# A change to a kernel

A Trainium2 kernel in raw Bass for eight cores. Each change is traced through the code before it is run; then its result is given, and at the end why.

## The inputs

From the reference program:

~~~python
D_MODEL = 1024
BATCH = 8
SEQ = 4096
DEPTH = 2
PLE_DIM = 256
N_MIXERS = 2
N_GLA_LAYERS = (DEPTH + 1) // 2
N_SWA_LAYERS = DEPTH // 2
GLA_HEADS = 4
GLA_DK = D_MODEL // 2 // GLA_HEADS
GLA_DV = D_MODEL // GLA_HEADS
GLA_LOWRANK = 16
GLA_TAU = 16.0
GLA_CHUNK = 64
GLA_IN_COLS = 2 * GLA_HEADS * GLA_DK + 2 * GLA_HEADS * GLA_DV + GLA_LOWRANK
SWA_HEAD_DIM = 64
SWA_Q_HEADS = D_MODEL // SWA_HEAD_DIM
SWA_KV_HEADS = 4
SWA_WINDOW = 128
SWA_BLOCK = 128
SWA_IN_COLS = (SWA_Q_HEADS + 2 * SWA_KV_HEADS) * SWA_HEAD_DIM
D_FF = 4 * D_MODEL
DEEPNORM_ALPHA = (2.0 * DEPTH) ** 0.25
DEEPNORM_BETA = (8.0 * DEPTH) ** -0.25
LN_EPS = 1e-5
RMS_EPS = 1e-5
kernel_name = 'hybrid_gla_swa_sink_deepnorm'
def setup_inputs(seed: int = 0) -> dict:
    key = jax.random.key(seed)
    ks = jax.random.split(key, 22)
    nrm = jax.random.normal
    f32 = jnp.float32
    D = D_MODEL
    x = nrm(ks[0], (BATCH, SEQ, D), f32)
    p = nrm(ks[1], (DEPTH, BATCH, SEQ, PLE_DIM), f32)
    gla_w_in = nrm(ks[2], (N_GLA_LAYERS, D, GLA_IN_COLS), f32) * D ** -0.5
    gla_w_gk_up = nrm(ks[3], (N_GLA_LAYERS, GLA_LOWRANK, GLA_HEADS * GLA_DK), f32) * GLA_LOWRANK ** -0.5
    gla_b_gk = 0.1 * nrm(ks[4], (N_GLA_LAYERS, GLA_HEADS * GLA_DK), f32)
    gla_norm_g = 1.0 + 0.02 * nrm(ks[5], (N_GLA_LAYERS, GLA_DV), f32)
    gla_w_out = nrm(ks[6], (N_GLA_LAYERS, GLA_HEADS * GLA_DV, D), f32) * (GLA_HEADS * GLA_DV) ** -0.5 * DEEPNORM_BETA
    swa_w_qkv = nrm(ks[7], (N_SWA_LAYERS, D, SWA_IN_COLS), f32) * D ** -0.5
    swa_b_qkv = 0.02 * nrm(ks[8], (N_SWA_LAYERS, SWA_IN_COLS), f32)
    swa_sinks = 0.5 * nrm(ks[9], (N_SWA_LAYERS, SWA_Q_HEADS), f32)
    swa_w_out = nrm(ks[10], (N_SWA_LAYERS, SWA_Q_HEADS * SWA_HEAD_DIM, D), f32) * (SWA_Q_HEADS * SWA_HEAD_DIM) ** -0.5 * DEEPNORM_BETA
    swa_b_out = 0.02 * nrm(ks[11], (N_SWA_LAYERS, D), f32)
    mlp_w_up = nrm(ks[12], (DEPTH, D, D_FF), f32) * D ** -0.5
    mlp_w_down = nrm(ks[13], (DEPTH, D_FF, D), f32) * D_FF ** -0.5 * DEEPNORM_BETA
    ln1_g = 1.0 + 0.02 * nrm(ks[14], (DEPTH, D), f32)
    ln1_b = 0.02 * nrm(ks[15], (DEPTH, D), f32)
    ln2_g = 1.0 + 0.02 * nrm(ks[16], (DEPTH, D), f32)
    ln2_b = 0.02 * nrm(ks[17], (DEPTH, D), f32)
    ple_w_proj = nrm(ks[18], (DEPTH, PLE_DIM, D), f32) * PLE_DIM ** -0.5
    ple_w_gate = nrm(ks[19], (DEPTH, D, D), f32) * D ** -0.5
    ple_b_gate = 0.02 * nrm(ks[20], (DEPTH, D), f32)
    return {'x': x, 'p': p,
            'gla_w_in': gla_w_in, 'gla_w_gk_up': gla_w_gk_up, 'gla_b_gk': gla_b_gk,
            'gla_norm_g': gla_norm_g, 'gla_w_out': gla_w_out,
            'swa_w_qkv': swa_w_qkv, 'swa_b_qkv': swa_b_qkv, 'swa_sinks': swa_sinks,
            'swa_w_out': swa_w_out, 'swa_b_out': swa_b_out,
            'mlp_w_up': mlp_w_up, 'mlp_w_down': mlp_w_down,
            'ln1_g': ln1_g, 'ln1_b': ln1_b, 'ln2_g': ln2_g, 'ln2_b': ln2_b,
            'ple_w_proj': ple_w_proj, 'ple_w_gate': ple_w_gate, 'ple_b_gate': ple_b_gate}
~~~

## The kernel

This version passes the check below. Parts that the changes do not touch are left out, as marked.

~~~python
from contextlib import ExitStack
import numpy as np
import concourse.bass as bass
import concourse.mybir as mybir
from concourse.bass_utils import run_bass_kernel_spmd
F32 = mybir.dt.float32
BF16 = mybir.dt.bfloat16
AF = mybir.ActivationFunctionType
ALU = mybir.AluOpType
ENGS = ["pe", "dve", "act", "pool", "sp"]
D = 1024
SEQ = 4096
NB = 8
G = 512
NT = G // 128
UW = 4096
ALPHA = float((2.0 * 2) ** 0.25)
LN_EPS = 1e-5
RMS_EPS = 1e-5
GLA_TAU = 16.0
# ... lines 21 to 26 stand in the diff
    count = [0]
    def __init__(self):
        self.i = None
# ... lines 30 to 38 stand in the diff
        self.writes = tuple(r.name if isinstance(r, Bank) else r for r in writes)
        self.dma_key = dma_key
# ... lines 41 to 46 stand in the diff
        self.ready = None
        self.rank = 0
        self.seq = 0
        self.token = None
        self.signal = False
        self.clock = None
        self.waits = None
        self.t0 = 0.0
        self.t1 = 0.0
class Until:
    def __init__(self, ready):
        self.ready = ready
# ... lines 59 to 65 stand in the diff
        self.ops = {e: [] for e in ENGS}
        self.last_w = {}
        self.readers = {}
        self.order = []
        self.free = {e: 0.0 for e in ENGS}
        self.dma_free = 0.0
        self.bank_free = {b: 0.0 for b in range(nbanks)}
        self.bank_users = {b: [] for b in range(nbanks)}
# ... lines 74 to 79 stand in the diff
                o.deps[id(w)] = w
            if r.startswith("ps"):
                for rd in self.readers.get(r, ()):
                    o.soft[id(rd)] = rd
        for r in o.writes:
            w = self.last_w.get(r)
            if w is not None:
                o.deps[id(w)] = w
            for rd in self.readers.get(r, ()):
                o.deps[id(rd)] = rd
        for r in o.reads:
            self.readers.setdefault(r, []).append(o)
        for r in o.writes:
            self.last_w[r] = o
# ... lines 94 to 96 left out
    def dep_time(self, o, eng):
        t = 0.0
        for ds in (o.deps, o.soft):
            for d in ds.values():
                e = d.t1 + (0.0 if d.eng == eng and d.dma_key is None else self.HOP)
# ... lines 102 to 104 left out
    def start_of(self, o):
        if o.ready is None:
            for ds in (o.deps, o.soft):
                for d in ds.values():
                    if not d.done:
                        return None
            for d in o.after:
                if not d.done:
                    return None
            o.ready = [(f, self.dep_time(o, f[0])) for f in o.forms]
        bank_t = 0.0
        if o.fill:
            if len(self.bank_free) < len(o.fill):
                return None
            bank_t = sorted(self.bank_free.values())[len(o.fill) - 1] + self.HOP
        best = None
        for f, t in o.ready:
            s = max(t, bank_t, self.free[f[0]])
            if best is None or s + f[2] < best[0]:
                best = (s + f[2], s, f)
        o.eng, o.fn, o.cost = best[2]
        return best[1]
    def commit(self, o, t0):
        for b in o.fill:
            i = min(self.bank_free, key=lambda k: (self.bank_free[k], k))
            del self.bank_free[i]
            b.i = i
            for u in self.bank_users[i]:
                o.deps[id(u)] = u
            self.bank_users[i] = []
        o.t0 = t0
        if o.dma_key is not None:
            self.free[o.eng] = t0 + 0.06
            self.dma_free = max(self.dma_free, t0) + o.cost / self.DMA_RATE
            o.t1 = self.dma_free + self.DMA_LAT
        else:
            self.free[o.eng] = t0 + o.cost
# ... lines 142 to 147 stand in the diff
                if u is not None:
                    us[id(u)] = u
            self.bank_users[b.i] = list(us.values())
        self.ops[o.eng].append(o)
        self.order.append(o)
    def op(self, eng, fn, reads=(), writes=(), cost=0.2, dma_key=None):
        o = Op([(eng, fn, cost)], reads, writes, dma_key)
        self.name(o)
        self.commit(o, self.start_of(o))
        return o
    def add(self, gen, rank, early=0.0):
        self.streams.append([rank, gen, None, [], early, False])
    def run(self):
        while True:
            moved = True
            while moved:
                moved = False
                for s in self.streams:
                    while not s[5] and len(s[3]) < self.WINDOW:
                        if s[2] is None:
# ... lines 168 to 173 left out
                        if isinstance(rq, Until):
                            if not rq.ready():
                                break
                        else:
                            self.name(rq)
                            s[3].append(rq)
# ... lines 180 to 182 left out
            for s in self.streams:
                behind = False
                for o in s[3]:
# ... lines 186 to 192 left out
                    key = (t, o.rank, s[0], o.seq)
# ... lines 194 to 202 left out
    def plan(self):
        for o in self.order:
            deps = dict(o.deps)
# ... lines 206 to 212 left out
        for o in self.order:
            if o.dma_key is not None:
                key = "d_" + str(o.dma_key)
                counts[key] = counts.get(key, 0) + 16
                o.token = (key, counts[key])
            elif o.signal:
                key = "e_" + o.eng
# ... lines 220 to 255 left out
    def emit_engine(self, eng, h, sems):
        for o in self.ops[eng]:
# ... lines 258 to 260 left out
            if o.token is not None:
                k, v = o.token
                ins.then_inc(sems[k], 16 if o.dma_key is not None else 1)
class Ring:
    def __init__(self, name, slots, units):
        self.name = name
        self.slots = slots
        self.units = units
        self.loaded = 0
        self.taken = 0
        self.used = set()
# ... lines 272 to 296 left out
L0_N = 26
L1_UNITS = dict(q=0, kv=2, wo=3, up=5, dn=13, gt=21)
L1_N = 23
UNITS = (L0_UNITS, L1_UNITS)
NU = L0_N + L1_N
# ... lines 302 to 304 left out
def prep_shared(inp):
# ... lines 306 to 321 left out
    wpj = np.stack([_tm(f(inp["ple_w_proj"][l]), 512) for l in range(2)])
# ... lines 323 to 336 left out
    for l in range(2):
        for nm in ("ln1_g", "ln1_b", "ln2_g", "ln2_b"):
            cols.append(f(inp[nm][l]).reshape(8, 128).T)
    small = np.ascontiguousarray(np.concatenate(cols, axis=1))
    assert small.shape[1] == SM_W, small.shape
    bgr = np.ascontiguousarray(f(inp["ple_b_gate"]))
    return dict(ws=ws, wpj=wpj, lnr=lnr, bor=bor, wgl=wgl, wgu=wgu, small=small, bgr=bgr)
def prep_core(x, p):
    T = x.shape[0]
    ng = T // G
    xt = np.ascontiguousarray(x.reshape(ng, G, 8, 128).transpose(0, 3, 2, 1)).reshape(ng, 128, 8 * G)
    pt = np.ascontiguousarray(p.reshape(2, ng, G, 2, 128).transpose(0, 1, 4, 3, 2)).reshape(2, ng, 128, 2 * G)
    return dict(x=np.ascontiguousarray(x), xt=xt, pt=pt)
def job_of(j):
    return (j // 4) * 2 + (j % 2), (j // 2) % 2
def build_nc(n_groups=8):
    T = n_groups * G
    NJ = 2 * n_groups
    nc = bass.Bass("TRN2", target_bir_lowering=False, dynamic_dma_scratch_size=8192)
    x_d = nc.dram_tensor("x", [T, D], F32, kind="ExternalInput").ap()
    xt_d = nc.dram_tensor("xt", [n_groups, 128, 8 * G], F32, kind="ExternalInput").ap()
    pt_d = nc.dram_tensor("pt", [2, n_groups, 128, 2 * G], F32, kind="ExternalInput").ap()
    ws_d = nc.dram_tensor("ws", [NU, 128, UW], F32, kind="ExternalInput").ap()
    wpj_d = nc.dram_tensor("wpj", [2, 128, 2048], F32, kind="ExternalInput").ap()
    lnr_d = nc.dram_tensor("lnr", [4, 128, 2 * D], F32, kind="ExternalInput").ap()
    bor_d = nc.dram_tensor("bor", [128, D], F32, kind="ExternalInput").ap()
    wgl_d = nc.dram_tensor("wgl", [128, 128], F32, kind="ExternalInput").ap()
    wgu_d = nc.dram_tensor("wgu", [16, 512], F32, kind="ExternalInput").ap()
    sm_d = nc.dram_tensor("small", [128, SM_W], F32, kind="ExternalInput").ap()
# ... lines 366 to 371 stand in the diff
    with st:
        def sb(name, shape, dt):
            return st.enter_context(nc.sbuf_tensor(name, shape, dt))
        h_tok = [sb(f"h{c}", [128, NT, D], F32) for c in range(2)]
        xT = [sb(f"xT{c}", [128, 8, G], BF16) for c in range(2)]
        hid = sb("hid", [128, 32, G], BF16)
        mring = [sb(f"mring{i}", [128, UW], BF16) for i in range(3)]
        sring = [sb(f"sring{i}", [128, UW], BF16) for i in range(3)]
        NAR = 33
        ar = sb("ar", [128, NAR * 512], BF16)
        fbuf = [sb(f"fbuf{i}", [128, G], F32) for i in range(4)]
        tmpa = [sb(f"tmpa{i}", [128, G], F32) for i in range(2)]
        lnr = sb("lnr_sb", [128, 2, D], F32)
        xnb = sb("xnb", [128, NT, D], BF16)
        S_f = sb("S_f", [128, 4, 256], F32)
        S_b = [sb(f"S_b{i}", [128, 4, 256], BF16) for i in range(2)]
        pT = sb("pT", [128, 2, G], BF16)
        wpj = sb("wpj_sb", [128, 2048], BF16)
# ... lines 390 to 397 left out
        rmask = sb("rmask", [128, G], BF16)
        nbgk = sb("nbgk", [128, 4], F32)
        esink = sb("esink", [128, 8], F32)
        mv = [sb(f"mv{c}", [128, NT, 2], F32) for c in range(2)]
        bst = [sb(f"bst{c}", [128, NT, 12], F32) for c in range(2)]
        lnv = [sb(f"lnv{c}", [128, NT], F32) for c in range(2)]
        rstd = [sb(f"rstd{c}", [128, NT], F32) for c in range(2)]
        nmr = [sb(f"nmr{c}", [128, NT], F32) for c in range(2)]
        ebl = sb("ebl", [128, 4, NT], F32)
# ... lines 407 to 413 left out
        def hn(c, t, hs=(0, 1)):
            return [f"h{c}_{t}_{hf}" for hf in hs]
        def xn(c, ts=range(NT), kcs=range(8)):
            return [f"xT{c}_{t}_{kc}" for t in ts for kc in kcs]
        qtT = [blk(hd) for hd in range(4)]
        ktT = [blk(4 + hd) for hd in range(4)]
        A_Q, A_K, A_V, A_G, A_KH, A_KHT, A_A, A_GKL, A_OG = 0, 4, 8, 16, 24, 26, 28, 30, 31
        v_tok = lambda t, hd: ar[:, (A_V + t * 2) * 512 + hd * 256:(A_V + t * 2) * 512 + (hd + 1) * 256]
        og = ar[:, A_OG * 512:(A_OG + 2) * 512]
        gkl = ar[0:16, A_GKL * 512:(A_GKL + 1) * 512]
# ... lines 424 to 431 stand in the diff
        S.op("pool", lambda h: h.dma_start(out=wgl[:].rearrange("p k j -> p (k j)"), in_=wgl_d[:, :]), writes=["wgl"], dma_key="c1", cost=1e5)
        S.op("pool", lambda h: h.dma_start(out=wub[0:16, 0:512], in_=wgu_d[:, :]), writes=["wub"], dma_key="c2", cost=1e5)
        S.op("pool", lambda h: h.dma_start(out=wub[32:33, :], in_=bgr_d[0:1, :]), writes=["wub0"], dma_key="c3", cost=1e4)
        S.op("pool", lambda h: h.dma_start(out=wub[64:65, :], in_=bgr_d[1:2, :]), writes=["wub1"], dma_key="c4", cost=1e4)
        S.op("sp", lambda h: h.dma_start(out=lnr[:, 0, :], in_=bor_d[:, :]), writes=["lnr"], dma_key="c5", cost=5e5)
        S.op("dve", lambda h: h.memset(identb[:], 1.0), writes=["identb"])
        S.op("pool", lambda h: h.affine_select(out=identb[:], in_=identb[:], pattern=[[-1, 128]], compare_op=ALU.is_equal, fill=0.0, base=0, channel_multiplier=1), reads=["identb"], writes=["identb"])
        S.op("dve", lambda h: h.memset(onesb[:], 1.0), writes=["onesb"])
        S.op("dve", lambda h: h.memset(mask2[:], 1.0), writes=["mask2"])
        S.op("pool", lambda h: h.affine_select(out=mask2[:, 0, :], in_=mask2[:, 0, :], pattern=[[-1, 128]], compare_op=ALU.is_gt, fill=0.0, base=0, channel_multiplier=1), reads=["mask2"], writes=["mask2"])
        S.op("pool", lambda h: h.affine_select(out=mask2[:, 1, :], in_=mask2[:, 1, :], pattern=[[1, 128]], compare_op=ALU.is_ge, fill=0.0, base=0, channel_multiplier=-1), reads=["mask2"], writes=["mask2"])
        S.op("dve", lambda h: h.memset(rmask[:], 1.0), writes=["rmask"])
        for t in range(NT):
            S.op("dve", lambda h, t=t: h.memset(rmask[:, t * 128:t * 128 + 1], 0.0), reads=["rmask"], writes=["rmask"])
        S.op("dve", lambda h: h.memset(S_f[:], 0.0), writes=[f"S_f{hd}" for hd in range(4)])
        S.op("dve", lambda h: h.memset(S_b[0][:], 0.0), writes=[f"S_b0_{hd}" for hd in range(4)])
        S.op("dve", lambda h: h.memset(kT[:, :, 0:128], 0.0), writes=["kTp"])
        S.op("dve", lambda h: h.memset(v_sb[:, 0, :], 0.0), writes=["v0"])
        S.op("dve", lambda h: h.tensor_scalar(out=nbgk[:], in0=small[:, SM_BGK:SM_BGK + 4], scalar1=-1.0, scalar2=None, op0=ALU.mult), reads=["small"], writes=["nbgk"])
        S.op("act", lambda h: h.activation(out=esink[:], in_=small[:, SM_SNK:SM_SNK + 8], func=AF.Exp), reads=["small"], writes=["esink"])
        S.op("act", lambda h: h.mul(out=lnr[:, 1, :], in_=lnr[:, 0, :], mul=1.0 / ALPHA), reads=["lnr"], writes=["lnr"], cost=1.1)
        S.op("sp", lambda h: h.dma_start(out=bos_d[:, :], in_=lnr[:, 1, :]), reads=["lnr"], writes=["bos"], dma_key="c6", cost=5e5)
        turns = [("pre", 0), ("pre", 1)]
        for j in range(NJ):
            turns.append(("post", j))
            if j + 2 < NJ:
                turns.append(("pre", j + 2))
        state = {"turn": 0, "lnr": 0, "lnr_used": 0, "pT": 0, "pT_used": 0, "wpj": 0, "wpj_used": 0, "up": 0}
        hid_read = [-1] * 4
        munits, sunits, lnseq = [], [], []
        for j in range(NJ):
            layer = job_of(j)[1]
            U = UNITS[layer]
            munits += [(layer, U["up"] + i) for i in range(8)] + [(layer, U["dn"] + i) for i in range(8)]
        for kind, j in turns:
            layer = job_of(j)[1]
            U = UNITS[layer]
            if kind == "post":
                sunits += [(layer, U["gt"]), (layer, U["gt"] + 1)]
                lnseq.append(2 * layer + 1)
            elif layer == 0:
                sunits += [(0, u) for u in (2, 0, 1, 3, 4, 5, 6, 7)]
                lnseq.append(0)
            else:
                sunits += [(1, u) for u in (0, 1, 2, 3, 4)]
                lnseq += [-1, 2]
# ... lines 478 to 496 stand in the diff
            return (k,) + R.slot(k)
        def lnr_loader():
            for i, e in enumerate(lnseq):
                yield Until(lambda i=i: state["lnr_used"] >= i)
                if e < 0:
                    yield O("sp", lambda h: h.dma_start(out=lnr[:, 0, :], in_=bos_d[:, :]), ["bos"], ["lnr"], 5e5, dma_key="lnr")
                else:
                    yield O("sp", lambda h, e=e: h.dma_start(out=lnr[:].rearrange("p a d -> p (a d)"), in_=lnr_d[e]), [], ["lnr"], 1e6, dma_key="lnr")
                state["lnr"] = i + 1
# ... lines 506 to 521 stand in the diff
            def f(h):
                for kc in range(8):
                    ins = h.matmul(ps[b.i][:], lhsT=wt[:, (m * 8 + kc) * 128:(m * 8 + kc + 1) * 128], rhs=xT[c][:, kc, :], start=(kc == 0), stop=(kc == 7))
                return ins
            return mmul(b, [wres] + xn(c), 1.71, f)
        def tm_op(b, wt, wres, t, c):
            def f(h):
                for kc in range(8):
                    ins = h.matmul(ps[b.i][:], lhsT=xT[c][:, kc, t * 128:(t + 1) * 128], rhs=wt[:, kc * 512:(kc + 1) * 512], start=(kc == 0), stop=(kc == 7))
                return ins
            return mmul(b, [wres] + xn(c, [t]), 1.71, f)
        def copy_op(out, in_, reads, writes, n=1.0, drop=()):
            return either([("act", lambda h: h.copy(out=out, in_=in_()), 0.6 * n), ("dve", lambda h: h.tensor_copy(out=out, in_=in_()), 0.66 * n)], reads, writes, drop)
        def ln_stats(c, t):
            for hf in range(2):
                yield O("dve", lambda h, hf=hf: h.bn_stats(out=bst[c][:, t, hf * 6:(hf + 1) * 6], in_=h_tok[c][:, t, hf * 512:(hf + 1) * 512]),
                        hn(c, t, [hf]), [f"bst{c}_{t}_{hf}"], 0.69)
            yield O("dve", lambda h: h.bn_aggr(out=mv[c][:, t, :], in_=bst[c][:, t, :]), [f"bst{c}_{t}_0", f"bst{c}_{t}_1"], [f"mv{c}_{t}"], 0.21)
# ... lines 540 to 549 stand in the diff
                for t in range(NT):
                    def f(h, t=t, bb=bb, half=half):
                        for i in range(4):
                            kc = half * 4 + i
                            ins = h.transpose(psb[bb[i // 2].i][:, (i % 2) * 512 + t * 128:(i % 2) * 512 + (t + 1) * 128], xnb[:, t, kc * 128:(kc + 1) * 128], identb[:])
                        return ins
                    yield O("pe", f, [f"xnb{t}", "identb"], bb, 0.3, fill=bb if t == 0 else ())
                for i in range(4):
# ... lines 558 to 562 left out
                    fa = lambda h, kc=kc, b=b, cs=cs, g_ap=g_ap, b_ap=b_ap: h.activation(out=xT[c][:, kc, :], in_=psb[b.i][:, cs], func=AF.Identity, scale=g_ap, bias=b_ap)
                    fv = lambda h, kc=kc, b=b, cs=cs, g_ap=g_ap, b_ap=b_ap: h.tensor_scalar(out=xT[c][:, kc, :], in0=psb[b.i][:, cs], scalar1=g_ap, scalar2=b_ap, op0=ALU.mult, op1=ALU.add)
                    yield either([("act", fa, 0.75), ("dve", fv, 0.55)], [b, "small"], xn(c, kcs=[kc]), drop=[b] if i % 2 == 1 else ())
        def ln_residual(c, i):
            yield Until(lambda: state["lnr"] > i)
            for t in range(NT):
                yield O("act", lambda h, t=t: h.activation(out=h_tok[c][:, t, :], in_=h_tok[c][:, t, :], func=AF.Identity, scale=rstd[c][:, t:t + 1], bias=nmr[c][:, t:t + 1]),
                        hn(c, t) + [f"rstd{c}_{t}", f"nmr{c}_{t}"], hn(c, t), 1.2)
                yield O("pool", lambda h, t=t: h.tensor_tensor(out=h_tok[c][:, t, :], in0=h_tok[c][:, t, :], in1=lnr[:, 0, :], op=ALU.mult), hn(c, t) + ["lnr"], hn(c, t), 2.45)
                yield O("pool", lambda h, t=t: h.tensor_tensor(out=h_tok[c][:, t, :], in0=h_tok[c][:, t, :], in1=lnr[:, 1, :], op=ALU.add), hn(c, t) + ["lnr"], hn(c, t), 2.45)
            state["lnr_used"] = i + 1
        def residual_add(c, t, half, b):
            sl = slice(half * 512, (half + 1) * 512)
            return O("dve", lambda h: h.scalar_tensor_tensor(out=h_tok[c][:, t, sl], in0=h_tok[c][:, t, sl], scalar=ALPHA, in1=ps[b.i][:], op0=ALU.mult, op1=ALU.add),
                     [b] + hn(c, t, [half]), hn(c, t, [half]), 0.68, drop=[b])
# ... lines 578 to 589 left out
        def pre0(c, g):
# ... lines 591 to 601 left out
            def chain(hd):
                X, E = fbuf[(hd % 2) * 2], fbuf[(hd % 2) * 2 + 1]
                xn, en = f"fb{(hd % 2) * 2}", f"fb{(hd % 2) * 2 + 1}"
# ... lines 605 to 619 left out
            def qk(hd, wq, wk):
                X, E = fbuf[(hd % 2) * 2], fbuf[(hd % 2) * 2 + 1]
                xn, en = f"fb{(hd % 2) * 2}", f"fb{(hd % 2) * 2 + 1}"
# ... lines 623 to 657 left out
            def stage_ab(t):
# ... lines 659 to 677 left out
                yield copy_op(blk(A_KH + pi), lambda b=b: psb[b.i][:, 0:512], [b], an(A_KH + pi), 0.8, drop=[b])
            def stage_cd(t):
# ... lines 680 to 682 left out
                sr, srn = S_b[tg % 2], f"S_b{tg % 2}_"
                sw, swn = S_b[(tg + 1) % 2], f"S_b{(tg + 1) % 2}_"
                bo = []
                for half in range(2):
                    b = Bank()
                    bo.append(b)
                    def f(h, b=b, half=half):
                        for q_ in range(2):
                            hd = half * 2 + q_
                            cs = slice(q_ * 256, q_ * 256 + 256)
# ... lines 693 to 695 left out
                    yield mmul(b, an(A_Q + half * 2, 2) + [f"{srn}{half * 2}", f"{srn}{half * 2 + 1}"] + an(A_A + pi) + an(A_V + 2 * t + half), 0.45, f, after=gates)
                for half in range(2):
                    b = Bank()
                    def f(h, b=b, half=half):
                        for q_ in range(2):
                            hd = half * 2 + q_
                            ins = h.matmul(ps[b.i][:, q_ * 256:(q_ + 1) * 256], lhsT=blk(A_KH + pi)[:, hd * 128:(hd + 1) * 128], rhs=v_tok(t, hd), start=True, stop=True)
                        return ins
                    yield mmul(b, an(A_KH + pi) + an(A_V + 2 * t + half), 0.25, f)
                    for q_ in range(2):
                        hd = half * 2 + q_
                        yield O("dve", lambda h, b=b, hd=hd, q_=q_: h.scalar_tensor_tensor(out=sw[:, hd, :], in0=S_f[:, hd, :], scalar=ebl[:, hd, t:t + 1], in1=ps[b.i][:, q_ * 256:(q_ + 1) * 256], op0=ALU.mult, op1=ALU.add),
                                [b, f"ebl{hd}", f"S_f{hd}"], [f"{swn}{hd}"], 0.48)
# ... lines 709 to 715 stand in the diff
                    yield O("act", lambda h, b=b, cs=cs, hd=hd: h.activation(out=blk(A_GKL)[:, 0:256], in_=ps[b.i][:, cs], func=AF.Square, accum_out=ssq[:, hd:hd + 1]), [b], an(A_GKL) + [f"ssq{hd}"], 0.58)
                yield O("act", lambda h: h.activation(out=lns[:], in_=ssq[:], func=AF.Ln, bias=RMS_EPS, scale=1.0 / 256.0), [f"ssq{hd}" for hd in range(4)], ["lns"], 0.2)
                yield O("act", lambda h: h.activation(out=rinv[:], in_=lns[:], func=AF.Exp, scale=-0.5, bias=HALF_LN), ["lns"], ["rinv"], 0.2)
                return bo
            def stage_og(t, bo):
                ts = slice(t * 128, (t + 1) * 128)
                for hd in range(4):
                    b = bo[hd // 2]
                    cs = slice((hd % 2) * 256, (hd % 2) * 256 + 256)
                    yield O("dve", lambda h, b=b, cs=cs, hd=hd: h.scalar_tensor_tensor(out=og[:, hd * 256:(hd + 1) * 256], in0=ps[b.i][:, cs], scalar=rinv[:, hd:hd + 1],
                                                                                        in1=ar[:, (A_G + 2 * t) * 512 + hd * 256:(A_G + 2 * t) * 512 + (hd + 1) * 256], op0=ALU.mult, op1=ALU.mult),
                                [b, "rinv"] + an(A_G + 2 * t + hd // 2), an(A_OG + hd // 2, 1, [hd % 2 * 2, hd % 2 * 2 + 1]), 0.48, drop=[b] if hd % 2 == 1 else ())
# ... lines 728 to 732 left out
                yield mmul(b, an(A_OG, 2) + ["identb"], 0.5, f)
                yield copy_op(xT[c][:, :, ts], lambda b=b: psb[b.i][:, 0:1024].rearrange("p (k i) -> p k i", k=8), [b], xn(c, [t]), 1.6, drop=[b])
            w2 = []
            yield from stage_ab(0)
            for t in range(NT):
                bo = yield from stage_cd(t)
                if t + 1 < NT:
                    yield from stage_ab(t + 1)
# ... lines 741 to 746 stand in the diff
            yield from wo_tile(c, NT - 1, w2)
            yield from ln_norm(c, NT - 1)
            yield from ln_transpose(c, SM_LNC)
            yield from ln_residual(c, li)
        def pre1(c, g):
            li = lnctr[0]
            lnctr[0] += 2
            U = L1_UNITS
            yield Until(lambda: state["lnr"] > li)
            for t in range(NT):
                yield O("pool", lambda h, t=t: h.tensor_tensor(out=h_tok[c][:, t, :], in0=h_tok[c][:, t, :], in1=lnr[:, 0, :], op=ALU.add), hn(c, t) + ["lnr"], hn(c, t), 2.45)
            state["lnr_used"] = li + 1
            for uq in range(2):
                k, wt, wres = yield from want(RS, 1, U["q"] + uq)
                for m in range(4):
# ... lines 762 to 764 left out
                    yield O("dve", lambda h, b=b, cc=cc: h.tensor_scalar(out=blk(cc), in0=ps[b.i][:], scalar1=small[:, SM_BQ + cc:SM_BQ + cc + 1], scalar2=0.125, op0=ALU.add, op1=ALU.mult),
                                [b, "small"], an(cc), 0.75, drop=[b])
                RS.used.add(k)
            k, wt, wres = yield from want(RS, 1, U["kv"])
            for m in range(2):
                b = Bank()
                yield fm_op(b, wt, wres, m, c)
                yield O("act", lambda h, b=b, m=m: h.activation(out=kT[:, m, 128:128 + G], in_=ps[b.i][:], func=AF.Identity, bias=small[:, SM_BK + m:SM_BK + m + 1], scale=1.0),
                            [b, "small"], [f"kT{m}"], 0.69, drop=[b])
            for t in range(NT):
                b = Bank()
                def f(h, b=b, t=t, wt=wt):
                    for kc in range(8):
                        ins = h.matmul(ps[b.i][:, 0:256], lhsT=xT[c][:, kc, t * 128:(t + 1) * 128], rhs=wt[:, 2048 + kc * 256:2048 + (kc + 1) * 256], start=(kc == 0), stop=(kc == 7))
# ... lines 779 to 832 left out
            for u in range(NUN + 1):
# ... lines 834 to 837 left out
                if u == 2:
                    for half in range(2):
                        w2.append((yield from want(RS, 1, U["wo"] + half)))
                if u >= 4 and u % 2 == 0:
                    yield from wo_tile(c, u // 2 - 2, w2)
            yield O("pool", lambda h: h.tensor_copy(out=kT[:, :, 0:128], in_=kT[:, :, G:G + 128]), ["kT0", "kT1"], ["kTp", "kT0", "kT1"], 0.5)
# ... lines 844 to 848 left out
        def mlp(c, j, layer):
            U = UNITS[layer]
            yield Until(lambda: state["up"] == j)
            ups = []
            for u in range(8):
                k, wt, wres = yield from want(RM, layer, U["up"] + u)
                for m in range(4):
                    mi = u * 4 + m
                    if m == 0 and u % 2 == 0:
                        yield Until(lambda u=u: hid_read[u // 2] >= j - 1)
                    b = Bank()
                    o = fm_op(b, wt, wres, m, c)
                    o.rank = MLP
# ... lines 862 to 870 stand in the diff
                for uu in range(4):
                    k, wt, wres = yield from want(RM, layer, U["dn"] + half * 4 + uu)
                    if half == 1 and uu == 3:
                        state["up"] = j + 1
                    for t in range(NT):
                        def f(h, b=banks[t], uu=uu, t=t, wt=wt):
                            for kc in range(8):
                                kk = uu * 8 + kc
                                ins = h.matmul(ps[b.i][:], lhsT=hid[:, kk, t * 128:(t + 1) * 128], rhs=wt[:, kc * 512:(kc + 1) * 512], start=(kk == 0), stop=(kk == 31))
                            return ins
                        o = O("pe", f, [wres] + [f"hid{uu * 8 + kc}" for kc in range(8)], [banks[t]], 1.71, fill=[banks[t]] if uu == 0 else (), after=ups if uu == 0 else ())
                        o.rank = MLP
                        yield o
                    RM.used.add(k)
# ... lines 885 to 890 left out
        def post(c, j, g, layer):
            li = lnctr[0]
            lnctr[0] += 1
            U = UNITS[layer]
            for t in range(NT):
                yield from ln_norm(c, t)
            yield from ln_transpose(c, SM_LNC + layer * 32 + 16)
            yield from ln_residual(c, li)
            w2 = []
            for half in range(2):
                w2.append((yield from want(RS, layer, U["gt"] + half)))
            yield Until(lambda: state["pT"] > j)
            br = 32 * (layer + 1)
            for t in range(NT):
                for half in range(2):
# ... lines 906 to 910 left out
                    def f(h, b=b, wt=wt, half=half, t=t):
                        for kc in range(8):
                            h.matmul(ps[b.i][:], lhsT=xT[c][:, kc, t * 128:(t + 1) * 128], rhs=wt[:, kc * 512:(kc + 1) * 512], start=(kc == 0), stop=False)
                        return h.matmul(ps[b.i][:], lhsT=onesb[br:br + 1, :], rhs=wub[br:br + 1, half * 512:(half + 1) * 512], start=False, stop=True)
                    yield mmul(b, [wres, "onesb", f"wub{layer}"] + xn(c, [t]), 1.95, f)
                    yield O("act", lambda h, b=b, sg=sg: h.activation(out=sg[:], in_=ps[b.i][:], func=AF.Tanh, scale=0.5), [b], [sn], 0.6, drop=[b])
                    b = Bank()
                    def f2(h, b=b, half=half, t=t):
                        for k2 in range(2):
                            ins = h.matmul(ps[b.i][:], lhsT=pT[:, k2, t * 128:(t + 1) * 128], rhs=wpj[:, (half * 2 + k2) * 512:(half * 2 + k2 + 1) * 512], start=(k2 == 0), stop=(k2 == 1))
                        return ins
                    yield mmul(b, ["wpj", "pT"], 0.45, f2)
                    yield O("dve", lambda h, b=b, sg=sg: h.scalar_tensor_tensor(out=sg[:], in0=sg[:], scalar=1.0, in1=ps[b.i][:], op0=ALU.add, op1=ALU.mult), [sn, b], [sn], 0.68, drop=[b])
                    yield O("dve", lambda h, sg=sg, t=t, hs=hs: h.scalar_tensor_tensor(out=h_tok[c][:, t, hs], in0=sg[:], scalar=0.5, in1=h_tok[c][:, t, hs], op0=ALU.mult, op1=ALU.add), [sn] + hn(c, t, [half]), hn(c, t, [half]), 0.9)
                if t == NT - 1:
                    for k, wt, wres in w2:
                        RS.used.add(k)
                    state["pT_used"] = j + 1
                if layer == 0:
                    yield copy_op(xnb[:, t, :], lambda t=t: h_tok[c][:, t, :], hn(c, t), [f"xnb{t}"], 1.4)
                    b = Bank()
                    def f3(h, b=b, t=t):
                        for kc in range(8):
                            ins = h.transpose(psb[b.i][:, kc * 128:(kc + 1) * 128], xnb[:, t, kc * 128:(kc + 1) * 128], identb[:])
                        return ins
                    yield mmul(b, [f"xnb{t}", "identb"], 0.5, f3)
                    yield copy_op(xT[c][:, :, t * 128:(t + 1) * 128], lambda b=b: psb[b.i][:, 0:1024].rearrange("p (k i) -> p k i", k=8), [b], xn(c, [t]), 1.6, drop=[b])
                else:
                    yield O("sp", lambda h, t=t: h.dma_start(out=y_d[g * G + t * 128:g * G + (t + 1) * 128, :], in_=h_tok[c][:, t, :]), hn(c, t), [f"y{c}_{t}"], 5e5, dma_key=f"y{c}_{t}")
        def my_turn(kind, j):
# ... lines 941 to 948 stand in the diff
                yield from (pre0(c, g) if layer == 0 else pre1(c, g))
                state["turn"] += 1
                yield from mlp(c, j, layer)
                yield from my_turn("post", j)
                yield from post(c, j, g, layer)
                if layer == 1 and j + 2 < NJ:
                    gn, _ = job_of(j + 2)
                    yield from load_x(c, gn)
# ... lines 957 to 968 stand in the diff
        sems = {k: st.enter_context(nc.semaphore(k)) for k in keys}
        with nc.Block() as block:
            @block.tensor
            def _(h):
                S.emit_engine("pe", h, sems)
            @block.vector
            def _(h):
                S.emit_engine("dve", h, sems)
            @block.scalar
            def _(h):
                S.emit_engine("act", h, sems)
            @block.gpsimd
            def _(h):
                S.emit_engine("pool", h, sems)
            @block.sync
            def _(h):
                S.emit_engine("sp", h, sems)
    return nc
def kernel(**inputs):
# ... lines 988 to 990 left out
    nc = build_nc(SEQ // G)
    in_maps = []
    for c in range(NB):
        m = dict(shared)
        m.update(prep_core(x[c], p[:, c]))
        in_maps.append(m)
    res = run_bass_kernel_spmd(nc, in_maps, core_ids=list(range(NB)))
    return np.stack([r["y"] for r in res.results], axis=0).astype(np.float32)
~~~

## The check

Each version is built for the chip and then run in the instruction-level simulator with its race detector on. The run must end, and the outputs must be finite and agree with the reference within bounds. A version can fail by a data race, a semaphore race, a deadlock, NaN or inf, wrong values, a read of memory that it has not written, or a refusal by the build. The simulator fills memory that was never written with NaN and refuses most reads of bytes that still belong to an earlier tile.

## Change 1, to the kernel above

~~~diff
--- before.py
+++ after.py
@@ -21,6 +21,7 @@
 HALF_LN = -0.6931471805599453
 QSCALE = float(128 ** -0.5)
 MLP = 1
+CAST = 2.4e6
 INF = 1e30
 class Bank:
     __slots__ = ("i", "name")
@@ -30,9 +31,9 @@
         Bank.count[0] += 1
         self.name = f"ps#{Bank.count[0]}"
 class Op:
-    __slots__ = ("forms", "eng", "fn", "cost", "reads", "writes", "dma_key", "fill", "drop", "after", "deps", "soft", "done",
+    __slots__ = ("forms", "eng", "fn", "cost", "reads", "writes", "dma_key", "fill", "drop", "after", "also", "deps", "soft", "done",
                  "ready", "rank", "seq", "token", "signal", "clock", "waits", "t0", "t1")
-    def __init__(self, forms, reads, writes, dma_key=None, fill=(), drop=(), after=()):
+    def __init__(self, forms, reads, writes, dma_key=None, fill=(), drop=(), after=(), also=()):
         self.forms = forms
         self.eng, self.fn, self.cost = forms[0]
         self.reads = tuple(r.name if isinstance(r, Bank) else r for r in reads)
@@ -41,6 +42,7 @@
         self.fill = tuple(fill)
         self.drop = tuple(drop)
         self.after = tuple(after)
+        self.also = tuple(also)
         self.deps = {}
         self.soft = {}
         self.done = False
@@ -59,7 +61,7 @@
 class Sched:
     HOP = 0.10
     DMA_LAT = 2.0
-    DMA_RATE = 190e3
+    DMA_RATE = 350e3
     WINDOW = 120
     SPARE = 4
     def __init__(self, nbanks=8):
@@ -74,6 +76,8 @@
         self.streams = []
         self.seq = 0
     def name(self, o):
+        for d in o.also:
+            o.deps[id(d)] = d
         for r in o.reads:
             w = self.last_w.get(r)
             if w is not None:
@@ -142,6 +146,7 @@
             o.t1 = t0 + o.cost + (0.2 if o.eng == "pe" else 0.05)
         o.done = True
         for b in o.drop:
+            assert b.i not in self.bank_free
             self.bank_free[b.i] = o.t1
             us = {}
             for u in [self.last_w.get(b.name)] + self.readers.get(b.name, []):
@@ -366,6 +371,7 @@
     bgr_d = nc.dram_tensor("bgr", [2, D], F32, kind="ExternalInput").ap()
     y_d = nc.dram_tensor("y", [T, D], F32, kind="ExternalOutput").ap()
     wsb_d = nc.dram_tensor("wsb", [NU, 128, UW], BF16).ap()
+    xtb_d = nc.dram_tensor("xtb", [n_groups, 128, 8 * G], BF16).ap()
     bos_d = nc.dram_tensor("bos", [128, D], F32).ap()
     S = Sched()
     st = ExitStack()
@@ -424,8 +430,8 @@
         A_PT = 8
         ps = [st.enter_context(nc.psum_tensor(f"ps{i}", [128, 512], F32)) for i in range(8)]
         psb = [p_[:].bitcast(BF16) for p_ in ps]
-        def O(eng, fn, reads, writes, cost, dma_key=None, fill=(), drop=(), after=()):
-            return Op([(eng, fn, cost)], reads, writes, dma_key, fill, drop, after)
+        def O(eng, fn, reads, writes, cost, dma_key=None, fill=(), drop=(), after=(), also=()):
+            return Op([(eng, fn, cost)], reads, writes, dma_key, fill, drop, after, also)
         def either(forms, reads, writes, drop=()):
             return Op(forms, reads, writes, drop=drop)
         S.op("sp", lambda h: h.dma_start(out=small[:], in_=sm_d[:, :]), writes=["small"], dma_key="c0", cost=3e5)
@@ -478,19 +484,42 @@
         RM = Ring("mring", mring, munits)
         RS = Ring("sring", sring, sunits)
         cast_done = set()
+        loads = {"mring": [], "sring": []}
+        bg = [L0_N + L1_UNITS["up"] + i for i in range(16)]
         def loader(R):
+            mine = loads[R.name]
             for k, (layer, u) in enumerate(R.units):
                 yield Until(lambda k=k: R.may_load(k))
                 buf, res = R.slot(k)
                 uid = u + (L0_N if layer else 0)
+                also = []
+                if R is RM and k < 3:
+                    yield Until(lambda: len(loads["sring"]) > 6)
+                    also = [loads["sring"][6]]
+                if uid in bg:
+                    cast_done.add(uid)
+                    yield Until(lambda uid=uid: f"wsb{uid}" in S.last_w)
                 if uid not in cast_done:
                     cast_done.add(uid)
-                    yield O("pool", lambda h, buf=buf, uid=uid: h.dma_start(out=buf[:], in_=ws_d[uid]), [], [res], 2.0e6, dma_key="c" + res)
+                    o = O("pool", lambda h, buf=buf, uid=uid: h.dma_start(out=buf[:], in_=ws_d[uid]), [], [res], CAST, dma_key="c" + res, also=also)
+                    mine.append(o)
+                    yield o
                     R.loaded = k + 1
-                    yield O("sp", lambda h, buf=buf, uid=uid: h.dma_start(out=wsb_d[uid], in_=buf[:]), [res], [f"wsb{uid}"], 1.0e6, dma_key="b" + res)
+                    yield O("sp", lambda h, buf=buf, uid=uid: h.dma_start(out=wsb_d[uid], in_=buf[:]), [res], [f"wsb{uid}"], 1.05e6, dma_key="b" + res)
                 else:
-                    yield O("sp", lambda h, buf=buf, uid=uid: h.dma_start(out=buf[:], in_=wsb_d[uid]), [f"wsb{uid}"], [res], 1.05e6, dma_key="l" + res)
+                    o = O("sp", lambda h, buf=buf, uid=uid: h.dma_start(out=buf[:], in_=wsb_d[uid]), [f"wsb{uid}"], [res], 1.05e6, dma_key="l" + res)
+                    mine.append(o)
+                    yield o
                     R.loaded = k + 1
+        def caster():
+            todo = [(16 + (3 * i) // 2, i, f"wsb{uid}", wsb_d[uid], ws_d[uid]) for i, uid in enumerate(bg)]
+            for j in range(2, NJ):
+                g, layer = job_of(j)
+                if layer == 0:
+                    todo.append((16 * (j - 2) - 10, 16 + g, f"xtb{g}", xtb_d[g], xt_d[g]))
+            for at, key, name, dst, src in sorted(todo, key=lambda e: e[0]):
+                yield Until(lambda at=at: len(loads["mring"]) > at)
+                yield O("pool", lambda h, dst=dst, src=src: h.dma_start(out=dst, in_=src), [], [name], CAST, dma_key=f"x{key}", also=[loads["mring"][at]])
         def want(R, layer, u):
             k = R.take(layer, u)
             yield Until(lambda: R.loaded > k)
@@ -506,16 +535,26 @@
         def p_loader():
             for j in range(NJ):
                 g, layer = job_of(j)
-                yield Until(lambda j=j: state["pT_used"] >= j)
+                yield Until(lambda j=j: state["pT_used"] >= j and len(loads["sring"]) > 5)
+                late = loads["sring"][5:6] if j == 0 else ()
                 if j % 2 == 0:
-                    yield O("pool", lambda h, layer=layer: h.dma_start(out=wpj[:], in_=wpj_d[layer]), [], ["wpj"], 1e6, dma_key="wpj")
-                yield O("pool", lambda h, layer=layer, g=g: h.dma_start(out=pT[:].rearrange("p k t -> p (k t)"), in_=pt_d[layer, g]), [], ["pT"], 5e5, dma_key="pT")
+                    yield O("pool", lambda h, layer=layer: h.dma_start(out=wpj[:], in_=wpj_d[layer]), [], ["wpj"], 1e6, dma_key="wpj", also=late)
+                yield O("pool", lambda h, layer=layer, g=g: h.dma_start(out=pT[:].rearrange("p k t -> p (k t)"), in_=pt_d[layer, g]), [], ["pT"], 5e5, dma_key="pT", also=late)
                 state["pT"] = j + 1
         def load_x(c, g):
-            yield O("pool", lambda h: h.dma_start(out=xT[c][:].rearrange("p k t -> p (k t)"), in_=xt_d[g]), [], xn(c), 2e6, dma_key=f"xT{c}")
+            if g < 2:
+                yield O("pool", lambda h: h.dma_start(out=xT[c][:].rearrange("p k t -> p (k t)"), in_=xt_d[g]), [], xn(c), CAST, dma_key=f"xT{c}", also=loads["sring"][1:2] if g else ())
+            else:
+                yield O("sp", lambda h: h.dma_start(out=xT[c][:].rearrange("p k t -> p (k t)"), in_=xtb_d[g]), [f"xtb{g}"], xn(c), 1.05e6, dma_key=f"yT{c}")
         def load_h(c, g):
+            late = ()
+            if g < 2:
+                yield Until(lambda: len(loads["sring"]) > 4 + 2 * g)
+                late = loads["sring"][4 + 2 * g:5 + 2 * g]
             for t in range(NT):
-                yield O("sp", lambda h, t=t: h.dma_start(out=h_tok[c][:, t, :], in_=x_d[g * G + t * 128:g * G + (t + 1) * 128, :]), [], hn(c, t), 5e5, dma_key=f"h{c}_{t}")
+                yield O("sp", lambda h, t=t: h.dma_start(out=h_tok[c][:, t, :], in_=x_d[g * G + t * 128:g * G + (t + 1) * 128, :]), [], hn(c, t), 5e5, dma_key=f"h{c}_{t}", also=late)
+            h_named.add(g)
+        h_named = set()
         def mmul(b, reads, n, f, after=()):
             return O("pe", f, reads, [b], n, fill=[b], after=after)
         def fm_op(b, wt, wres, m, c):
@@ -540,10 +579,11 @@
             yield O("act", lambda h: h.activation(out=lnv[c][:, t:t + 1], in_=mv[c][:, t, 1:2], func=AF.Ln, bias=LN_EPS, scale=1.0), [f"mv{c}_{t}"], [f"lnv{c}_{t}"], 0.2)
             yield O("act", lambda h: h.activation(out=rstd[c][:, t:t + 1], in_=lnv[c][:, t:t + 1], func=AF.Exp, scale=-0.5), [f"lnv{c}_{t}"], [f"rstd{c}_{t}"], 0.2)
         def ln_norm(c, t):
-            yield O("dve", lambda h: h.tensor_scalar(out=xnb[:, t, :], in0=h_tok[c][:, t, :], scalar1=mv[c][:, t, 0:1], scalar2=rstd[c][:, t:t + 1], op0=ALU.subtract, op1=ALU.mult),
-                    hn(c, t) + [f"mv{c}_{t}", f"rstd{c}_{t}"], [f"xnb{t}"], 0.8)
             yield O("dve", lambda h: h.tensor_scalar(out=nmr[c][:, t:t + 1], in0=mv[c][:, t, 0:1], scalar1=rstd[c][:, t:t + 1], scalar2=-1.0, op0=ALU.mult, op1=ALU.mult),
                     [f"mv{c}_{t}", f"rstd{c}_{t}"], [f"nmr{c}_{t}"], 0.2)
+            fv = lambda h: h.tensor_scalar(out=xnb[:, t, :], in0=h_tok[c][:, t, :], scalar1=mv[c][:, t, 0:1], scalar2=rstd[c][:, t:t + 1], op0=ALU.subtract, op1=ALU.mult)
+            fa = lambda h: h.activation(out=xnb[:, t, :], in_=h_tok[c][:, t, :], func=AF.Identity, scale=rstd[c][:, t:t + 1], bias=nmr[c][:, t:t + 1])
+            yield either([("dve", fv, 1.0), ("act", fa, 1.23)], hn(c, t) + [f"mv{c}_{t}", f"rstd{c}_{t}", f"nmr{c}_{t}"], [f"xnb{t}"])
         def ln_transpose(c, col):
             for half in range(2):
                 bb = [Bank(), Bank()]
@@ -709,7 +749,7 @@
                     for q_ in range(2):
                         hd = half * 2 + q_
                         yield O("dve", lambda h, b=b, hd=hd, q_=q_: h.scalar_tensor_tensor(out=S_f[:, hd, :], in0=S_f[:, hd, :], scalar=ebl[:, hd, t:t + 1], in1=ps[b.i][:, q_ * 256:(q_ + 1) * 256], op0=ALU.mult, op1=ALU.add),
-                                    [b, f"ebl{hd}", f"S_f{hd}"], [f"S_f{hd}"], 0.48, drop=[b])
+                                    [b, f"ebl{hd}", f"S_f{hd}"], [f"S_f{hd}"], 0.48, drop=[b] if q_ else ())
                 for hd in range(4):
                     b = bo[hd // 2]
                     cs = slice((hd % 2) * 256, (hd % 2) * 256 + 256)
@@ -741,6 +781,7 @@
                 if t == 1:
                     for half in range(2):
                         w2.append((yield from want(RS, 0, U["wo"] + half)))
+                    yield Until(lambda: g in h_named)
                 yield from stage_og(t, bo)
                 if t > 0:
                     yield from wo_tile(c, t - 1, w2)
@@ -862,9 +903,10 @@
                     ups.append(o)
                     yield o
                     i = mi % len(tmpa)
-                    yield O("act", lambda h, b=b, i=i: h.activation(out=tmpa[i][:], in_=ps[b.i][:], func=AF.Relu), [b], [f"tmpa{i}"], 0.6, drop=[b])
-                    fq = lambda h, i=i, mi=mi: h.tensor_tensor(out=hid[:, mi, :], in0=tmpa[i][:], in1=tmpa[i][:], op=ALU.mult)
-                    yield either([("dve", fq, 0.88), ("pool", fq, 1.04)], [f"tmpa{i}"], [f"hid{mi}"])
+                    yield O("act", lambda h, b=b, i=i: h.activation(out=tmpa[i][:], in_=ps[b.i][:], func=AF.Relu), [b], [f"tmpa{i}"], 0.6)
+                    fs = lambda h, i=i, mi=mi: h.activation(out=hid[:, mi, :], in_=tmpa[i][:], func=AF.Square)
+                    fq = lambda h, b=b, i=i, mi=mi: h.tensor_tensor(out=hid[:, mi, :], in0=tmpa[i][:], in1=ps[b.i][:], op=ALU.mult)
+                    yield either([("act", fs, 0.63), ("dve", fq, 0.69)], [f"tmpa{i}", b], [f"hid{mi}"], drop=[b])
                 RM.used.add(k)
             for half in range(2):
                 banks = [Bank() for t in range(NT)]
@@ -941,8 +983,9 @@
             yield Until(lambda: turns[state["turn"]] == (kind, j))
         def chain_stream(c):
             g0, _ = job_of(c)
+            if c:
+                yield Until(lambda: len(loads["sring"]) > 2)
             yield from load_x(c, g0)
-            yield from load_h(c, g0)
             for j in range(c, NJ, 2):
                 g, layer = job_of(j)
                 yield from my_turn("pre", j)
@@ -957,12 +1000,15 @@
                     yield from load_h(c, gn)
                 state["turn"] += 1
         turns.append(None)
-        S.add(loader(RM), 0)
+        S.add(chain_stream(0), 0)
         S.add(loader(RS), 1)
-        S.add(lnr_loader(), 2)
-        S.add(p_loader(), 3)
-        S.add(chain_stream(0), 4)
-        S.add(chain_stream(1), 5)
+        S.add(chain_stream(1), 2)
+        S.add(loader(RM), 3)
+        S.add(lnr_loader(), 4)
+        S.add(p_loader(), 5)
+        S.add(caster(), 6)
+        S.add(load_h(0, 0), 7)
+        S.add(load_h(1, 1), 8)
         S.run()
         S.op("sp", lambda h: None, reads=[f"y{c}_{t}" for c in range(2) for t in range(NT)])
         keys = S.plan()
~~~

### Trace

1. The hunks, in order.
- `CAST` constant; the `also` slot and argument on `Op`; `DMA_RATE` 350e3 (a model number only).
- `name` copies `also` into `deps`; `commit` asserts that a dropped bank is not already free.
- New DRAM buffer `xtb_d`, bf16, [n_groups,128,4096]; `O` passes `also`.
- `loader`: lists `loads`, background units `bg`, and gates on `mring` loads 0 to 2. New stream `caster` casts DRAM to DRAM on `pool`, with keys `x{key}`.
- `p_loader`, `load_x` and `load_h` get gates; `load_x` for g>=2 reads `xtb` through `sp`, key `yT{c}`; new set `h_named`.
- `ln_norm`: `nmr` comes first, and `xnb` is made on DVE or ACT.
- State update: the bank is dropped only at q_=1. `pre0` waits for `h_named`.
- MLP: the bank is held until the square; forms are ACT `Square` or DVE relu times PSUM.
- `chain_stream` loses `load_h`; the streams are reordered and three are added.

2. `also`. Could a dependency be attached to an operation that never gets a token? Each `also` element comes from `loads[...]`, whose members are DMA operations, and `plan` gives every committed DMA `o.token = (key, counts[key])`. `start_of` returns None while `not d.done`, so the dependent commits after its predecessor. `mine.append(o)` precedes `yield o`, so an element may be listed before it is named, but it is named on that same pull. An engine therefore waits only on work committed earlier, and `also` cannot form a cycle between queues. What remains is streams that starve each other at scheduling time.

3. Startup gates. `sunits` for job 0 is (2,0,1,3,4,5,6,7), in three slots. `chain_stream(0)` has no gate and loads xT0. `chain_stream(1)` needs more than 2 sring loads, and three slots give that at once. `load_h(0,0)` needs index 4, `p_loader` index 5, and `load_h(1,1)` and the first three mring loads index 6. Index 6 needs the slot of index 3, an input-projection unit of `pre0`; the wo pair is asked for at t==1. Does `pre0` need anything gated before that? The printed part needs h first at `wo_tile`, after `yield Until(lambda: g in h_named)`, and needs no mring unit. That wait for g=0 needs index 4, which is loaded before the wo units 6 and 7 that `want` has just obtained. For g=1, index 6 belongs to job 0 and is earlier still. No starvation here.

4. Who writes h under that name before the first read? `load_h` names all four tiles and then runs `h_named.add(g)`. `wo_tile(c, t - 1, w2)` first runs at t=1, after the Until. For g>=2, `load_h(c, gn)` runs in the chain before the next `pre0`, and adds gn. The residual reads then find `last_w` on `hn(c,t)`. Lines 591 to 601 are left out, so an earlier read there cannot be excluded, but none is printed. Closed on the printed lines.

5. `bg` and `caster`. `bg` is the 16 layer-1 mlp units. mring indices: job 0 is 0..15, job 1 is 16..31, job 2 (group 0, layer 1) is 32..47. Unit i is wanted at 32+i, and its cast is released at 16+(3i)//2: i=0 at 16, i=8 at 28 against 40, i=15 at 38 against 47. Release is always before need. The loader waits on `f"wsb{uid}" in S.last_w`, then its read depends on the cast. Entries are sorted by `at`, so `xtb` entries between (22 for j=4, 38 for j=5) do not hold back an earlier one. Later jobs read the same wsb names, written once.

6. `load_x` for g>=2 has no Until on `xtb{g}`. Could it be named before its writer, so that it reads unwritten DRAM? For j=4 the writer is released once load 22 exists; the read is yielded after `post` of job 2, whose mlp needed mring loads 32..47. For j=13 the release is 16*11-10=166, while job 11's mlp needs 176..191. At least 25 loads lie between, over three slots, so many passes of `run` pull the caster first. Its whole list is 22 entries, under `WINDOW = 120`. The read therefore finds `last_w["xtb{g}"]`. Both sides are [128,4096] bf16 on `sp`, so no cast on HWDGE; the caster casts from `pool`, where the Trainium skill's DMA page places casts (SWDGE).

7. Semaphores. `x0..x15` and `x18..x23` are each used once. `yT{c}` repeats, but each use rewrites `xn(c)` and so waits for the readers of the last load. Slot keys repeat only after PE readers and the `b` store are done. An older count waited for by the caster can only be exceeded by a load issued after the first landed. 22 + 2 keys are added to roughly fifty.

8. MLP. `tmpa` = relu(x); the square is relu² in either form, since relu(x)*x = relu(x)². The DVE form has one PSUM input; the ACT form reads SBUF and writes bf16 SBUF; both are legal. Could ACT's relu and DVE's product meet in one bank? The product reads `tmpa{i}`, which relu writes, so it follows. At the drop, `bank_users` takes the last writer and all readers of the bank, the relu and the square among them, so the next fill waits for both.

9. Do longer-held banks starve the scheduler? The square now holds a bank while waiting for job j-1's readers of `hid`. Those are down matmuls whose four banks per half are filled at uu==0. Up unit 0 of job j, mring index 16(j)+0, reuses the slot of half 1 uu=1 of job j-1, so its load commits after those matmuls commit, and these depend on uu=0. Remaining down matmuls need no new fill, only weights. They proceed, the square follows, and the bank is freed. No starvation.

10. The assertion in `commit`. The state update formerly dropped its bank twice; now `drop=[b] if q_ else ()`. The q_=1 operation has soft dependencies on every earlier reader of the bank because its name begins with "ps", so the drop is last. `ln_transpose` drops at odd i with `bb[i//2]`, `stage_og` at odd hd, `residual_add` and the `post` sites once per fresh Bank. Drops in lines 605 to 657 and 779 to 832 are not printed; the verdict does not guess at them.

11. `ln_norm`. `nmr` = -mean*rstd precedes and is in the reads of `xnb`; rstd*h + nmr equals the DVE form. The later `ln_residual` writes h after the operation that makes `xnb` has read it. Values agree.

12. Weighing: no fault was found. The riskiest new access is the ungated read of `xtb{g}`, closed by the caster's release at `16 * (j - 2) - 10`, ahead of the mlp that precedes the read. Residual doubt is a drop in left-out lines meeting the new assertion and the builder's handling of a DRAM-to-DRAM cast. The forecast is that this version passes.

Verdict before the run: it passes the check (chance of passing: 82 in 100).

### Result

The version passed the check. It also gave the right result on a Trainium2 chip.

## Why change 1 passed

A near version failed with a semaphore race:

~~~text
SemaphoreRace: SP (I-29630) waits for semaphore $137 d_x1 >= 32, which can be met by Pool (I-28548) (incremented it to 32) and also by Pool (I-28588) (incremented it to 96): on hardware the wait may pass after either.
~~~

From that version to this one:

~~~diff
--- before.py
+++ after.py
@@ -495,6 +495,6 @@
                 also = []
                 if R is RM and k < 3:
-                    yield Until(lambda: len(loads["sring"]) > 3)
-                    also = [loads["sring"][3]]
+                    yield Until(lambda: len(loads["sring"]) > 6)
+                    also = [loads["sring"][6]]
                 if uid in bg:
                     cast_done.add(uid)
@@ -513,9 +513,9 @@
                     R.loaded = k + 1
         def caster():
-            todo = [(16 + (3 * i) // 2, i % 2, f"wsb{uid}", wsb_d[uid], ws_d[uid]) for i, uid in enumerate(bg)]
+            todo = [(16 + (3 * i) // 2, i, f"wsb{uid}", wsb_d[uid], ws_d[uid]) for i, uid in enumerate(bg)]
             for j in range(2, NJ):
                 g, layer = job_of(j)
                 if layer == 0:
-                    todo.append((16 * (j - 2) - 10, 2 + g % 2, f"xtb{g}", xtb_d[g], xt_d[g]))
+                    todo.append((16 * (j - 2) - 10, 16 + g, f"xtb{g}", xtb_d[g], xt_d[g]))
             for at, key, name, dst, src in sorted(todo, key=lambda e: e[0]):
                 yield Until(lambda at=at: len(loads["mring"]) > at)
@@ -546,5 +546,5 @@
                 yield O("pool", lambda h: h.dma_start(out=xT[c][:].rearrange("p k t -> p (k t)"), in_=xt_d[g]), [], xn(c), CAST, dma_key=f"xT{c}", also=loads["sring"][1:2] if g else ())
             else:
-                yield O("sp", lambda h: h.dma_start(out=xT[c][:].rearrange("p k t -> p (k t)"), in_=xtb_d[g]), [f"xtb{g}"], xn(c), 1.05e6, dma_key=f"xT{c}")
+                yield O("sp", lambda h: h.dma_start(out=xT[c][:].rearrange("p k t -> p (k t)"), in_=xtb_d[g]), [f"xtb{g}"], xn(c), 1.05e6, dma_key=f"yT{c}")
         def load_h(c, g):
             late = ()
~~~

The easiest place to break was the semaphore of the `caster` DMAs. They are DRAM-to-DRAM copies on `pool`, and no `caster` copy depends directly on an earlier one, only on `also=[loads["mring"][at]]`. The near version keyed the weight casts `i % 2`, so `x1` carried i = 1, 3, 5, 7, 9, 11, 13, 15. Counting 16 each, i = 3 ends at 32 and i = 11 at 96, the two increments in the message.

The SP wait for 32 is likely the first load of the i = 3 unit, mring index 35. The cast of i = 11 is released by load 32, which reads the i = 0 copy, so nothing printed makes it wait for the i = 3 cast to land (the cast of i = 13 does wait, through load 35). So the count could reach 32 without the i = 3 data having landed.

The key `i`, with `16 + g` for the `xtb` copies, gives 16 + 6 = 22 semaphores (x0 to x15, x18 to x23), each raised once to 16. A wait for 16 then has one source.

The deciding rule is in the message and in the Trainium skill's DMA page: when two DMAs in flight share a semaphore, a wait that counts only one of them can be met by the other; one semaphore per in-flight slot avoids this. Stale weights on a chip from the near version: not run.

The trace in hindsight. The forecast was right. Step 7 decided it: "`x0..x15` and `x18..x23` are each used once" is the fact that the near version lacked, though step 12 ranked the `xtb{g}` read as riskier. Recounted: casts released at 16 to 38 against needs at 32 to 47; `xtb` entries at 22 and 38 for j = 4 and 5; 166 against 176 to 191 for j = 13; 22 caster entries; mring index 16j reuses the slot of 16j − 3, half 1 uu = 1. Steps 3, 4, 6, 9 and 10 rest partly on left-out lines (`may_load`, the `run` loop, parts of `pre0`, other drops). The pass settles the doubts about the new assertion, the DRAM-to-DRAM cast and starvation.

To carry over. When a change adds background DMAs that do not wait for one another, count how many can be in flight per semaphore key and check that each wait's count can be reached only after its own DMA has landed. Rotating two keys is not enough when a later copy on a key is ordered neither after a wait that does not count it nor after the landing of the copies which that wait counts.
